# A change to a kernel

A Trainium2 kernel in raw Bass. Each change is traced through the code before it is run; then its result is given, and at the end why.

## The inputs

From the reference program:

~~~python
D_MODEL = 1024
BATCH = 1
SEQ = 1024
DEPTH = 1
GLA_HEADS = 4
GLA_DK = 64
GLA_DV = 128
GLA_KEY_W = GLA_HEADS * GLA_DK
GLA_VAL_W = GLA_HEADS * GLA_DV
GLA_GATE_RANK = 16
GLA_GATE_NORMALIZER = 16.0
GLA_CHUNK = 64
POOL_GROUPS = 4
POOL_WINDOWS = (2, 4, 8, 16)
POOL_W = D_MODEL // 2
POOL_GW = POOL_W // POOL_GROUPS
IN_WIDTHS = (GLA_KEY_W, GLA_KEY_W, GLA_VAL_W, GLA_VAL_W, GLA_GATE_RANK, POOL_W, D_MODEL, D_MODEL)
D_IN = sum(IN_WIDTHS)
N_GROUPS = 4
EXPERTS_PER_GROUP = 8
N_EXPERTS = N_GROUPS * EXPERTS_PER_GROUP
TOP_K_IN_GROUP = 2
D_EXPERT = 256
MOE_BLOCK = 128
NORM_EPS = 1e-6
MIX_WIDTH = D_MODEL
CONV_WIDTH = MIX_WIDTH // 2
ATTN_HEADS = 8
HEAD_DIM = (MIX_WIDTH - CONV_WIDTH) // ATTN_HEADS
ATTN_WIDTH = ATTN_HEADS * HEAD_DIM
CONV_K = 3
DILATED_CONFIGS = ((128, 1), (512, 4), (2048, 16))
Q_BLOCK = 128
NUM_BUCKETS = 32
MAX_DISTANCE = 1024
EPS = 1e-6
NEG = -1e30
_drawn_inputs = setup_inputs
def setup_inputs(seed=0):
    out = dict(first_inputs(seed))
    for name, value in second_inputs(seed + 1).items():
        if name != "x":
            out[name + "_2"] = value
    return out
def setup_inputs(seed=0):
    import zlib
    import numpy as np
    out = dict(_drawn_inputs(seed))
    spreads = {}
    factors = {'b_router_group': 7.763,
     'b_router_expert': 3.416,
     'conv_b_2': 8.0,
     'q_norm_w_2': 8.0,
     'k_norm_w_2': 8.0,
     'rel_bias_2': 3.091}
    for name, (base, spread) in spreads.items():
        noise = np.random.default_rng([zlib.crc32(name.encode()), seed]).standard_normal(out[name].shape)
        drawn = base * np.exp(spread * noise) if base else spread * noise
        out[name] = __import__('jax').numpy.asarray(drawn.astype(out[name].dtype))
    for name, factor in factors.items():
        out[name] = (out[name] * factor).astype(out[name].dtype)
    return out
~~~

## The kernel

This version passes the check below. Parts that the changes do not touch are left out, as marked.

~~~python
import numpy as np
import concourse.bass as bass
from concourse import mybir
F32 = mybir.dt.float32
F32R = mybir.dt.float32r
BF16 = mybir.dt.bfloat16
I32 = mybir.dt.int32
U32 = mybir.dt.uint32
ALU = mybir.AluOpType
ACTF = mybir.ActivationFunctionType
AX_X = mybir.AxisListType.X
P = 128
T = 1024
D = 1024
NT = T // P
KC = D // P
EPS = 1e-6
NEG = -1e30
NE = 32
# ... lines 20 to 23 left out
KB = 1024
NU = 64
TERMS = ((0, 0), (0, 1), (1, 0))
def constants():
# ... lines 28 to 30 left out
    same = (p[:, None] // 64) == (p[None, :] // 64)
# ... lines 32 to 43 left out
    order = ["ident", "cumtri", "blk", "upper", "ones", "inv", "iota", "base", "tok"]
    at, n = {}, 0
    for k in order:
        at[k] = (n, c[k].shape[1])
# ... lines 48 to 75 left out
class Count:
    def __init__(self, nc, name, step):
        self.sem = nc.alloc_semaphore(name)
# ... lines 79 to 82 left out
        self.name, self.pieces, self.sem, self.after = name, pieces, f"w{slot}", after
        self.landed = (self.sem, (name, len(pieces) - 1))
# ... lines 85 to 87 left out
class Kernel:
# ... lines 89 to 104 left out
    def sb(self, name, shape, dt, off):
        return self.nc.alloc_sbuf_tensor_at(name, shape, dt, offset=self.base + off)
# ... lines 107 to 111 left out
    def hit(self, name, key=None, step=1):
        if name not in self.count:
            self.count[name] = Count(self.nc, name, step)
        c = self.count[name]
        c.n += step
        if self.dry:
            c.value[key] = c.n
        assert key is None or c.value[key] == c.n, (name, key)
        return c.sem, step
    def dma(self, name, key=None):
        return self.hit(name, key, 16)
    def at(self, name, key=None):
        if self.dry:
            return None, 0
        return self.count[name].sem, self.count[name].value[key]
# ... lines 127 to 132 left out
    def bank(self, key, n=0):
        if key not in self.banks:
            while self.nbank % 8 + n > 8 or any(self.nbank % 8 + j in self.kept for j in range(n)):
                self.nbank += 1
            self.put(key, self.nbank % 8, n)
            self.nbank += n
        return self.banks[key]
    def put(self, key, b, n):
        if key not in self.banks:
# ... lines 142 to 145 left out
    def emptied(self, key):
        if self.dry:
            return []
        return [self.at(*self.empties[x]) if x in self.empties else
                self.at("act_emptied" if x in self.count["act_emptied"].value else "dve_emptied", x) for x in self.had[key]]
    def add_tile(self, name, pieces, slot, raw, hi, lo, after=None):
        self.tile[name] = Tile(self, name, pieces, slot, raw, hi, lo, after)
# ... lines 153 to 160 left out
    sb = k.sb
# ... lines 162 to 171 left out
    k.stat = sb("stat", [P, 96], F32, o + 6304)
# ... lines 173 to 181 left out
    k.x1d = k.dram("x1d", [T, D])
# ... lines 183 to 186 left out
def block_one(k):
    sb, a = k.sb, k.a
# ... lines 189 to 236 left out
    after = [("full", ends[19])] + [("full", ends[20])] * 3
# ... lines 238 to 295 left out
    k.bf = rt("bf", [1, 32])
    assert o <= 67 * KB
# ... lines 298 to 307 stand in the diff
    return w.rearrange("(p k) n -> p k n", p=P)
def experts(k):
    sb, a = k.sb, k.a
    order = [("g", 0), ("u", 0), ("g", 1), ("u", 1)]
    for e in range(NE):
        if e + 2 < NE:
            order += [("g", e + 2), ("u", e + 2)]
        order.append(("d", e))
    k.worder = order
    k.wat = {x: i for i, x in enumerate(order)}
# ... lines 318 to 331 stand in the diff
    for e in range(NE + 1):
        mine = []
        for _ in range(3):
            if n < len(order) and n - 5 <= (k.wat["g", e + 1] if e + 1 < NE else len(order)):
                mine.append(n)
                n += 1
        k.splits.append(mine)
# ... lines 339 to 350 stand in the diff
            pieces.append([(0, 8, 0, 128, w2[:, o1 + c * P:o1 + (c + 1) * P].rearrange("(k p) n -> p k n", p=P)),
                           (0, 8, 128, 256, w2[:, o2 + c * P:o2 + (c + 1) * P].rearrange("(k p) n -> p k n", p=P))])
# ... lines 353 to 356 left out
    ends += [("qk", 2 * j + 1) for j in range(4)] + [("vz", c, 7) for c in range(4)]
    k.b_ends = ends
    raw, hi, lo = part_bufs(k, "wB", [193 * KB, 169 * KB], [143 * KB, 159 * KB, 175 * KB], [151 * KB, 185 * KB, 183 * KB, 167 * KB])
    for i, p in enumerate(pieces):
        r = 1 if i % 2 and 3 <= i < 12 else 0
        place = {0: (2, 2), 1: (1, 3), 12: (0, 0), 13: (1, 3)}.get(i, (i % 2, i % 2))
# ... lines 363 to 377 stand in the diff
    k.H2 = (k.khi, k.klo)
# ... lines 379 to 391 left out
    k.vs = [sb(f"vs{i}", [P, 256], F32, o) for i, o in enumerate((203 * KB, 204 * KB, 12032, 13056))]
# ... lines 393 to 414 left out
def load_tile(k, sp, name):
    t = k.tile[name]
    for j, (k0, k1, c0, c1, src) in enumerate(t.pieces):
        sp.dma_start(t.raw[:, k0:k1, c0:c1], src).then_inc(*k.dma(t.sem, (name, j)))
def round_tile(k, act, name):
    t = k.tile[name]
    act.wait_ge(*(k.at("w_scaled", name) if name[0] == "B" else k.at(*t.landed)))
    if t.after:
        act.wait_ge(*k.at(*t.after))
    act.activation(t.hi[:, 0:t.kk, 0:t.cc], t.raw[:, 0:t.kk, 0:t.cc], ACTF.Copy).then_inc(*k.hit("w_hi", name))
def scale_tile(k, dve, name):
    t = k.tile[name]
    dve.wait_ge(*k.at(*t.landed))
    dve.tensor_tensor(t.raw[:], t.raw[:], fa(k.vecs[:, 24:25], [(1, 8), (0, 256)]), ALU.mult).then_inc(*k.hit("w_scaled", name))
def rest_tile(k, dve, name):
    t = k.tile[name]
    dve.wait_ge(*k.at("w_hi", name))
    dve.tensor_tensor(t.lo[:, 0:t.kk, 0:t.cc], t.raw[:, 0:t.kk, 0:t.cc], t.hi[:, 0:t.kk, 0:t.cc],
                      ALU.subtract).then_inc(*k.hit("w_lo", name))
def product_channels(k, pe, key, name, c0, X, nk, k0=0, parts=((0, 512), (512, 512))):
# ... lines 435 to 441 left out
def product_tokens(k, pe, key, name, lhs, order=tuple(range(KC))):
    t, bk = k.tile[name], k.bank(key, 1)
    for c in order:
        for j, (x, w) in enumerate(TERMS):
            ins = pe.matmul(k.ps[:, bk, 0:256], lhs(x, c), (t.hi, t.lo)[w][:, c, :],
                            start=(c == order[0] and j == 0), stop=(c == order[-1] and j == 2))
    return ins
# ... lines 449 to 470 left out
        pe.wait_ge(*k.at("w_lo", ("A", tile)))
# ... lines 472 to 477 left out
        pe.wait_ge(*k.at("w_lo", ("A", tile)))
# ... lines 479 to 541 left out
    key = ("inc", c4)
# ... lines 543 to 556 left out
        key = ("r", c, i)
# ... lines 558 to 581 left out
    key = ("pm", g)
# ... lines 583 to 590 left out
    key = ("st", i)
# ... lines 592 to 600 left out
    key = ("o", i)
# ... lines 602 to 619 left out
    key = ("ot", i)
# ... lines 621 to 646 left out
def tensor_out(k, pe):
    def out_proj(i, tt):
        key = ("op", i, tt)
        pe.wait_ge(*k.at("w_lo", ("O", tt)))
# ... lines 651 to 656 left out
        product_tokens(k, pe, key, ("O", tt), lhs).then_inc(*k.hit("full", key))
# ... lines 658 to 669 left out
    def rows(i):
        pe.wait_ge(*k.at("rows_vector", ("row_onehot", i)))
# ... lines 672 to 677 left out
    for i in range(NT + 1):
# ... lines 679 to 698 left out
        if i > 0:
# ... lines 700 to 703 left out
            ins.then_inc(*k.hit("logits", i - 1))
# ... lines 705 to 707 left out
    pe.wait_ge(*k.at("rows_vector", "counted"))
# ... lines 709 to 715 left out
def tensor_up(k, pe, q, s, parts):
    for c in range(KC):
        for j, (x, w) in enumerate(TERMS):
# ... lines 719 to 724 stand in the diff
    v = k.sgm[q][:].rearrange("p (f j) -> p j f", j=2)
    for j in range(2):
        ins = pe.transpose(k.ps[:, 4, j * P:(j + 1) * P], v[:, j, :], k.ident)
    return ins
def tensor_down(k, pe, q, parts):
    wv = [x[:].rearrange("p (j h q) n -> p j h (q n)", j=2, h=2) for x in parts]
    for half in range(2):
        for f in range(2):
            for j, (x, w) in enumerate(TERMS):
# ... lines 734 to 736 left out
def tensor_experts(k, pe):
    def turn(e):
        pe.wait_ge(*k.at(f"xg{e % 3}_in", e))
        if e > 1:
            pe.wait_ge(*k.at("xT_lo", e - 1))
        tensor_turn_rows(k, pe, e % 3, turned_bank(e)).then_inc(*k.hit("xg_turned", e))
    def up(e):
        q = e % 2
        pe.wait_ge(*k.at("xT_lo", e))
        if e >= 2:
            pe.wait_ge(*k.at("gated", e - 2))
        for s, kind in enumerate("gu"):
            t = k.tile[kind, e]
            pe.wait_ge(*k.at("w_lo", t.name))
            tensor_up(k, pe, q, s, (t.hi, t.lo)).then_inc(*k.hit("e_used", t.name))
# ... lines 752 to 758 left out
    def down(e):
# ... lines 760 to 764 left out
        pe.wait_ge(*k.at("w_lo", t.name))
        tensor_down(k, pe, e % 2, (t.hi, t.lo)).then_inc(*k.hit("e_used", t.name))
    pe.wait_ge(*k.at("dve_emptied", ("rows",)))
    pe.wait_ge(*k.at("rows_vector", "overflow_known"))
# ... lines 769 to 778 left out
    up(NE - 1)
    down(NE - 2)
# ... lines 781 to 788 stand in the diff
    ins.then_inc(*k.hit("o_tensor", "o_rows"))
    pe.wait_ge(*k.at("o_tables", "o_rows_known"))
# ... lines 791 to 806 left out
def tensor_last_norm(k, pe):
    def turn(i):
        key = ("hs", i)
        bk = k.bank(key, 2)
        for t in k.emptied(key):
            pe.wait_ge(*t)
        pe.wait_ge(*k.at("scaled", ("hs_scaled", i)))
# ... lines 814 to 832 stand in the diff
        for m in range(2):
            key = ("c", 2 * n + m)
            for t in k.bank(key, 2) * 0 or k.emptied(key):
                pe.wait_ge(*t)
            product_channels(k, pe, key, ("B", n), m * P, k.H2, KC).then_inc(*k.hit("full", key))
    for j in range(9):
        if j < 8:
            name, key = ("B", 8 + j // 2), ("qk", j)
            k.put(key, 2 * (j % 3), 2)
            for t in k.emptied(key):
                pe.wait_ge(*t)
            pe.wait_ge(*k.at("w_lo", name))
            product_channels(k, pe, key, name, (j % 2) * P, k.H2, KC).then_inc(*k.hit("full", key))
        if j > 0:
            key = ("ms", j - 1)
            bs = k.put(key, 6, 2)
            for t in k.emptied(key):
# ... lines 850 to 855 left out
    for c in range(2, 4):
        name = ("B", 12 + c)
        pe.wait_ge(*k.at("w_lo", name))
        for i in range(NT):
# ... lines 860 to 862 left out
            product_tokens(k, pe, key, name, lambda x, d: k.H2[x][:, d, i * P:(i + 1) * P]).then_inc(*k.hit("full", key))
# ... lines 864 to 1005 left out
def scalar_pre_decay(k, act, hf):
# ... lines 1007 to 1009 left out
    act.activation(flat(k.eb[:]), bps, ACTF.Exp, scale=1.0 / 16).then_inc(*k.hit("gate_scalar", ("decay", hf)))
    act.wait_ge(*k.at("gate_vector", ("end_gap", hf)))
    act.activation(k.e_[:], k.e_[:], ACTF.Exp, scale=1.0 / 16).then_inc(*k.hit("gate_scalar", ("end_decay", hf)))
    act.activation(k.a_[:], bps, ACTF.Exp, scale=-1.0 / 16).then_inc(*k.hit("act_emptied", ("b", hf)))
# ... lines 1014 to 1017 left out
def scalar_gla(k, act):
    def rows(c, i):
        key = ("r", c, i)
# ... lines 1021 to 1027 left out
    for i in range(NT):
# ... lines 1029 to 1035 left out
        for h in range(4):
            act.activation(k.osc[i % 2][:, h * P:(h + 1) * P], k.ps[:, ob + h % 2, (h // 2) * P:(h // 2 + 1) * P], ACTF.Square,
                           accum_out=k.stat[:, 16 + 4 * i + h:17 + 4 * i + h]).then_inc(*k.hit("squared", ("o_squared", (i, h))))
        act.wait_ge(*k.at("inverted", ("o_inverse", i)))
        s = k.stat[:, 16 + 4 * i:20 + 4 * i]
        act.activation(s, s, ACTF.Sqrt).then_inc(*k.hit("rooted", ("o_root", i)))
# ... lines 1042 to 1044 left out
    for g in range(4):
        if g == 2:
            scalar_split_o(k, act, NT - 1)
        key = ("pm", g)
        act.wait_ge(*k.at("full", key))
        bk = k.bank(key)
        act.activation(k.mhi[:, g, :], flat(k.ps[:, bk:bk + 2, :]), ACTF.Copy, scale=k.vecs[:, g:g + 1]).then_inc(*k.hit("hi_made", ("m_hi", g)))
# ... lines 1052 to 1055 left out
def scalar_branches(k, act):
    act.wait_ge(*k.at("dve_emptied", ("pm", 3)))
    for tt in range(4):
        if tt < 3:
            round_tile(k, act, ("A", 18 + tt))
        else:
            round_tile(k, act, ("O", 0))
# ... lines 1063 to 1065 left out
            act.activation(k.ghi[:, m, :], k.sg[0][m % 2][:], ACTF.Copy).then_inc(*k.hit("hi_made", ("merged_hi", m)))
def scalar_out(k, act):
# ... lines 1068 to 1073 stand in the diff
            if n >= 2:
                act.wait_ge(*k.at("logits", n - 2))
# ... lines 1076 to 1078 left out
        if i < NT:
            act.wait_ge(*k.at("dve_emptied", ("op", i, 3)))
            if i >= 2:
                act.wait_ge(*k.at("full", ("h2", i - 2)))
                act.wait_ge(*k.at(f"h2d{i % 2}_out", i - 2))
            act.wait_ge(*k.at("w_lo", ("O", 3)))
# ... lines 1085 to 1090 stand in the diff
        act.wait_ge(*k.at("xg_turned", e))
        if e >= 2:
            act.wait_ge(*k.at("e_used", ("u", e - 2)))
        bk = turned_bank(e)
        act.activation(k.xT[q][0][:], k.ps[:, bk:bk + 2, :].rearrange("p b (k t) -> p (b k) t", t=P), ACTF.Copy).then_inc(*k.hit("xT_hi", e))
    def gate(e):
        q = e % 2
        act.wait_ge(*k.at("e_used", ("u", e)))
# ... lines 1099 to 1101 left out
    def act_turned(e):
        q = e % 2
        act.wait_ge(*k.at("act_turned", e))
        if e >= 2:
# ... lines 1106 to 1126 stand in the diff
        for j, n in enumerate(k.splits[e]):
            if j == len(k.splits[e]) - 1 and e + 2 < NE:
                turned(e + 2)
            round_tile(k, act, k.worder[n])
        if e == NE - 2:
# ... lines 1132 to 1134 left out
            round_tile(k, act, ("B", 12))
            down(e)
        elif e == NE - 1:
            act_turned(e)
            round_tile(k, act, ("B", 13))
# ... lines 1140 to 1144 left out
            if e >= 1:
                down(e - 1)
# ... lines 1147 to 1154 stand in the diff
    act.wait_ge(*k.at("o_tensor", ("o_turned", j)))
    act.activation(k.xT[0][0][:], k.ps[:, 0:2, :].rearrange("p b (k t) -> p (b k) t", t=P), ACTF.Copy).then_inc(*k.hit("o_scalar", ("o_xT_hi", j)))
# ... lines 1157 to 1159 left out
    act.activation(k.aT[0][0][:], k.ps[:, 4, 0:256].rearrange("p (j t) -> p j t", j=2), ACTF.Copy).then_inc(*k.hit("o_scalar", ("o_aT_hi", j)))
    act.wait_ge(*k.at("o_tensor", ("o_down", j)))
# ... lines 1162 to 1184 stand in the diff
        act.wait_ge(*k.at("full", ("hs", i)))
        bk = k.bank(("hs", i))
        act.activation(k.khi[:, :, i * P:(i + 1) * P], k.ps[:, bk:bk + 2, :].rearrange("p b (k t) -> p (b k) t", t=P),
                       ACTF.Copy).then_inc(*k.hit("hi_made", ("hs_hi", i)))
# ... lines 1189 to 1203 stand in the diff
    values(NT - 1)
def take_tokens(k, act, c, i, n):
    key = ("vz", c, i)
    if n >= 4:
        act.wait_ge(*k.at(f"vz{n % 4}_out", n - 4))
# ... lines 1209 to 1212 left out
def scalar_project2(k, act):
# ... lines 1214 to 1219 left out
    for c in range(4):
        round_tile(k, act, ("B", 2 * c + 1))
# ... lines 1222 to 1224 left out
        round_tile(k, act, ("B", 2 * c + 2))
# ... lines 1226 to 1233 left out
    for j in range(9):
        if j < 8:
            if j % 2 == 0:
                round_tile(k, act, ("B", 9 + j // 2 if j < 6 else 14))
# ... lines 1238 to 1240 left out
            act.activation(k.sq[:], src, ACTF.Square).then_inc(*k.hit("qk_squared", j))
        if j > 0:
# ... lines 1243 to 1246 left out
            act.activation(k.rs[:], src, ACTF.Sqrt, bias=k.vecs[:, 23:24]).then_inc(*k.hit("act_emptied", ("ms", n)))
# ... lines 1248 to 1250 left out
            round_tile(k, act, ("B", 15))
        for i in range(NT):
            take_tokens(k, act, c, i, 8 * c + i)
def scalar_attention(k, act):
    act.wait_ge(*k.at("full", ("vz", 3, 7)))
    t = k.tile["C", 0]
    for u in range(NU + 6):
# ... lines 1258 to 1268 left out
        if 48 <= u < 56:
            if u == 48:
                act.wait_ge(*k.at(t.sem, (t.name, 0)))
# ... lines 1272 to 1402 left out
    key = ("inc", c4)
# ... lines 1404 to 1438 left out
        key = ("pm", g)
# ... lines 1440 to 1455 left out
def vector_gla_out(k, dve, i):
    dve.wait_ge(*k.at("squared", ("o_squared", (i, 3))))
# ... lines 1458 to 1487 left out
def vector_out(k, dve):
    def take(i, tt):
        key = ("op", i, tt)
# ... lines 1491 to 1495 left out
    for i in range(1, 4):
        rest_tile(k, dve, ("O", i))
# ... lines 1498 to 1503 left out
    for i in range(NT + 1):
        if i < NT:
            take(i, 1)
# ... lines 1507 to 1512 stand in the diff
            rstd(k, dve, k.stat[:, 48 + i:49 + i], 1.0 / D, ("h2_inverse", i))
# ... lines 1514 to 1516 left out
            dve.scalar_tensor_tensor(k.h2[i % 2][:], k.x1[:, i, :], k.stat[:, 48 + i:49 + i], k.g2b[:], ALU.mult,
# ... lines 1518 to 1521 left out
def vector_route(k, dve, i):
# ... lines 1523 to 1527 left out
    dve.wait_ge(*k.at("logits", i))
# ... lines 1529 to 1551 left out
def vector_rank(k, dve, i):
# ... lines 1553 to 1562 left out
    dve.tensor_scalar(k.rowhot[:, i % 2, 1, :], k.cs("iota"), k.rank[:, i, 1:2], None, ALU.is_equal).then_inc(*k.hit("rows_vector", ("row_onehot", i)))
def vector_rows(k, dve):
# ... lines 1565 to 1573 left out
    dve.tensor_copy(k.row3[:, 0:3], k.rtok[:, 0:3]).then_inc(*k.hit("rows_vector", "first_rows"))
    dve.tensor_tensor(k.rowi[:, 0:NE], k.rtok[:], k.none_i[:], ALU.add).then_inc(*k.hit("rows_vector", "gather_rows"))
# ... lines 1576 to 1581 left out
    dve.tensor_copy(k.ovi[:, 16:17], k.bf[:, 0:1]).then_inc(*k.hit("rows_vector", "count_known"))
    dve.tensor_copy(k.total[:], tot).then_inc(*k.hit("rows_vector", "overflow_known"))
# ... lines 1584 to 1633 left out
def vector_experts(k, dve):
# ... lines 1635 to 1637 left out
    def turned(e):
        q = e % 2
        dve.wait_ge(*k.at("xT_hi", e))
        bk = turned_bank(e)
        dve.tensor_tensor(k.xT[q][1][:], k.ps[:, bk:bk + 2, :].rearrange("p b (k t) -> p (b k) t", t=P), k.xT[q][0][:],
                          ALU.subtract).then_inc(*k.hit("xT_lo", e))
# ... lines 1644 to 1647 left out
    def act_turned(e):
        q = e % 2
        dve.wait_ge(*k.at("aT_hi", e))
# ... lines 1651 to 1667 stand in the diff
        for j, n in enumerate(k.splits[e]):
            if j == len(k.splits[e]) - 1 and e + 2 < NE:
                turned(e + 2)
            rest_tile(k, dve, k.worder[n])
# ... lines 1672 to 1674 left out
            scale_tile(k, dve, ("B", 12))
            scale_tile(k, dve, ("B", 13))
            gate(e + 1)
            down(e)
        elif e == NE - 1:
            act_turned(e)
            rest_tile(k, dve, ("B", 12))
# ... lines 1682 to 1696 left out
    rest_tile(k, dve, ("B", 13))
    scale_tile(k, dve, ("B", 0))
# ... lines 1699 to 1706 stand in the diff
        dve.tensor_tensor(k.olo_w[s][:], k.oraw[s % 2][:], k.ohi_w[s][:], ALU.subtract).then_inc(*k.hit("o_vector", ("o_w_lo", (j, s))))
# ... lines 1708 to 1716 left out
    dve.tensor_copy(k.ya[0][:, 512:1024], k.ps[:, 6, :]).then_inc(*k.hit("o_vector", ("o_ya_second", j)))
    dve.wait_ge(*k.at("o_ya_out", j))
def vector_last_norm(k, dve):
# ... lines 1720 to 1722 left out
    def first(i):
        q = i % 2
        dve.wait_ge(*k.at(f"x{i}", "sum"))
        dve.wait_ge(*k.at(f"yg0{q}_in", i))
        dve.scalar_tensor_tensor(k.xr[i][:], k.yg[0][q][:], k.wgt[:, i, 0:1], k.xr[i][:], ALU.mult,
                                 ALU.add).then_inc(*k.hit("combined", (i, 0)))
    def second(i):
# ... lines 1730 to 1732 left out
        if i >= 2:
            dve.wait_ge(*k.at("squared", ("x2_squared", i - 2)))
            dve.wait_ge(*k.at("x2_gained", i - 2))
        dve.scalar_tensor_tensor(k.ug[q][:], k.yg[1][q][:], k.wgt[:, i, 1:2], k.xr[i][:], ALU.mult,
                                 ALU.add).then_inc(*k.hit("combined", (i, 1)))
        dve.wait_ge(*k.at("combined", (i, 1)))
        if i == 0:
            dve.wait_ge(*k.at("gfb_in"))
        dve.tensor_tensor(k.xr[i][:], k.ug[q][:], k.gfb[:], ALU.mult).then_inc(*k.hit("x2_gained", i))
    def norms(i):
        s1, s2, both = k.stat[:, 64 + 2 * i:65 + 2 * i], k.stat[:, 65 + 2 * i:66 + 2 * i], k.stat[:, 64 + 2 * i:66 + 2 * i]
        dve.wait_ge(*k.at("squared", ("ug_squared", i)))
        dve.wait_ge(*k.at("squared", ("x2_squared", i)))
# ... lines 1746 to 1748 left out
    def turned(i):
        bk = k.bank(("hs", i))
        dve.wait_ge(*k.at("hi_made", ("hs_hi", i)))
        dve.tensor_tensor(k.klo[:, :, i * P:(i + 1) * P], k.ps[:, bk:bk + 2, :].rearrange("p b (k t) -> p (b k) t", t=P),
                          k.khi[:, :, i * P:(i + 1) * P], ALU.subtract).then_inc(*k.hit("dve_emptied", ("hs", i)))
    first(0)
    second(0)
    first(1)
# ... lines 1757 to 1767 stand in the diff
def vector_project2(k, dve):
    def V(ins):
# ... lines 1770 to 1782 left out
    for c in range(4):
        rest_tile(k, dve, ("B", 2 * c + 1))
        scale_tile(k, dve, ("B", 2 * c + 2))
# ... lines 1786 to 1793 left out
        rest_tile(k, dve, ("B", 2 * c + 2))
        if c > 0:
            scale_tile(k, dve, ("B", 2 * c + 3))
# ... lines 1797 to 1805 left out
            scale_tile(k, dve, ("B", 3))
# ... lines 1807 to 1813 left out
            rest_tile(k, dve, ("B", 9 + j // 2 if j < 6 else 14))
            if j < 6:
                scale_tile(k, dve, ("B", 10 + j // 2 if j < 4 else 14))
# ... lines 1817 to 1833 left out
    scale_tile(k, dve, ("B", 15))
    rest_tile(k, dve, ("B", 15))
def vector_attention(k, dve):
# ... lines 1837 to 1845 left out
    for u in range(NU + 6):
# ... lines 1847 to 1880 left out
        if 49 <= u <= 56:
# ... lines 1882 to 1884 left out
            if c == 7:
                ins.then_inc(*k.hit("w_lo", t.name))
# ... lines 1887 to 1895 left out
def vector_final(k, dve):
    dve.wait_ge(*k.at("attended", NU - 1))
    for tt in range(4):
        if tt < 3:
            rest_tile(k, dve, ("C", tt + 1))
        for i in range(NT):
# ... lines 1902 to 1907 left out
            dve.scalar_tensor_tensor(k.ost[q][:], k.x3[tt % 2][:, i, :], k.stat[:, 64 + 2 * i:65 + 2 * i], k.ps[:, k.bank(key), 0:256],
                                     ALU.mult, ALU.add).then_inc(*k.hit("dve_emptied", key))
def gpsimd_first(k, pool):
    pool.wait_ge(*k.at("dve_emptied", ("bias",)))
    pool.dma_start(k.gad, k.ex[:]).then_inc(*k.dma("gad_out"))
    pool.wait_ge(*k.at("full", ("u", 3)))
    for j in range(16):
        pool.wait_ge(*k.at("act_emptied", ("gate", j)))
        pool.dma_start(k.sgd[j * P:(j + 1) * P, :], k.stage[j % 2][:]).then_inc(*k.dma(f"sg{j % 2}_out", j))
    for i in range(NT):
        pool.wait_ge(*k.at("scaled", ("h2_scaled", i)))
        pool.dma_start(k.h2d[i * P:(i + 1) * P, :], k.h2[i % 2][:]).then_inc(*k.dma(f"h2d{i % 2}_out", i))
def gpsimd_gather(k, pool, s, rows):
    return pool.indirect_dma_start(k.xg[s][:], None, k.h2d, bass.IndirectOffsetOnAxis(rows, 0), bounds_check=T - 1, oob_is_err=False)
def gpsimd_scatter(k, pool, q, block):
    return pool.indirect_dma_start(k.y2d, bass.IndirectOffsetOnAxis(k.rowy[:, block:block + 1], 0), k.ya[q][:], None,
                                   bounds_check=2 * T - 1, oob_is_err=False)
def gpsimd_experts(k, pool):
    def gather(e):
        pool.wait_ge(*k.at("xg_turned", e - 3))
        gpsimd_gather(k, pool, e % 3, k.rowi[:, e:e + 1]).then_inc(*k.dma(f"xg{e % 3}_in", e))
    def scatter(e):
# ... lines 1930 to 1937 stand in the diff
    for e in range(3):
        gpsimd_gather(k, pool, e, k.row3[:, e:e + 1]).then_inc(*k.dma(f"xg{e}_in", e))
    pool.wait_ge(*k.at("rows_vector", "gather_rows"))
    pool.wait_ge(*k.at("dve_emptied", ("rows",)))
    pool.wait_ge(*k.at("rows_vector", "overflow_known"))
    gather(3)
    gather(4)
    for e in range(NE + 1):
        if e + 5 < NE:
# ... lines 1947 to 1954 stand in the diff
    gpsimd_gather(k, pool, 0, k.rowi[:, NE + j:NE + j + 1]).then_inc(*k.dma("o_xg_in", j))
    pool.wait_ge(*k.at("o_scalar", ("o_ya_first", j)))
    pool.wait_ge(*k.at("o_vector", ("o_ya_second", j)))
    gpsimd_scatter(k, pool, 0, NE + j).then_inc(*k.dma("o_ya_out", j))
    pool.wait_ge(*k.at("o_ya_out", j))
def store_tokens(k, pool, c, i, n):
    pool.wait_ge(*k.at("act_emptied", ("vz", c, i)))
    dst = (k.vd if c < 2 else k.zd)[i * P:(i + 1) * P, (c % 2) * 256:(c % 2) * 256 + 256]
    pool.dma_start(dst, k.vs[n % 4][:]).then_inc(*k.dma(f"vz{n % 4}_out", n))
def gpsimd_second(k, pool):
# ... lines 1965 to 1967 left out
    for c in range(4):
        pool.wait_ge(*k.at("hi_made", ("yc_hi", c)))
        pool.wait_ge(*k.at("conv_vector", ("yc_lo", c)))
        pool.dma_start(k.ycd[0, c * P:(c + 1) * P, :], k.yh[:].bitcast(F32)).then_inc(*k.dma("yh_out", c))
        pool.dma_start(k.ycd[1, c * P:(c + 1) * P, :], k.yl[:].bitcast(F32)).then_inc(*k.dma("yl_out", c))
# ... lines 1973 to 1975 left out
    pool.wait_ge(*k.at("full", ("vz", 3, 7)))
# ... lines 1977 to 1981 left out
    for tt in range(4):
        for i in range(NT):
            q, n = i % 4, 8 * tt + i
            pool.wait_ge(*k.at("dve_emptied", ("f", tt, i)))
            pool.dma_start(k.out[i * P:(i + 1) * P, tt * 256:tt * 256 + 256], k.ost[q][:]).then_inc(*k.dma(f"out{q}", n))
    for q in range(4):
        pool.wait_ge(*k.at(f"out{q}", 28 + q))
def sync_first(k, sp):
    a = k.a
    for i in range(4):
        sp.dma_start(k.xt[i][:], a["x"][i * P:(i + 1) * P, :]).then_inc(*k.dma(f"x{i}", "in"))
    load_tile(k, sp, ("A", 0))
    for i in range(4, NT):
        sp.dma_start(k.xt[i][:], a["x"][i * P:(i + 1) * P, :]).then_inc(*k.dma(f"x{i}", "in"))
# ... lines 1996 to 2006 left out
    for j, (dst, src) in enumerate(small):
        sp.dma_start(dst, src, allow_slow_non_contiguous=j in (3, 4, 5, 10)).then_inc(*k.dma("small_in", j))
    for j, (dst, src) in enumerate(((k.oh, a["c_onehot"]), (k.ex, a["c_extra"]), (k.rb2, a["rel_bias_2"]))):
        sp.dma_start(dst[:], src).then_inc(*k.dma("relin_in", j))
    for i in range(1, 19):
        sp.wait_ge(*k.at("w_lo", ("A", i - 1)))
        load_tile(k, sp, ("A", i))
def sync_branches(k, sp):
    def gates(m):
        for s in range(2):
# ... lines 2017 to 2019 left out
            sp.dma_start(k.sg[s][m % 2][:], k.sgd[j * P:(j + 1) * P, :]).then_inc(*k.dma(f"sgl{s}{m % 2}_in", m))
# ... lines 2021 to 2025 left out
    for tt in range(4):
        if tt < 2:
            sp.wait_ge(*k.at("w_lo", ("A", 18 + tt)))
            load_tile(k, sp, ("A", 19 + tt))
        if tt == 3:
            load_tile(k, sp, ("O", 0))
            sp.wait_ge(*k.at("w_lo", ("A", 20)))
            load_tile(k, sp, ("O", 1))
# ... lines 2034 to 2038 left out
    for i in range(NT):
        sp.dma_start(k.x1[:, i, :], k.a["x"][i * P:(i + 1) * P, :]).then_inc(*k.dma(f"x{i}", "res"))
    for i in range(2, 4):
        sp.wait_ge(*k.at("w_lo", ("O", i - 2)))
        load_tile(k, sp, ("O", i))
    sp.wait_ge(*k.at("lo_made", ("merged_lo", 7)))
    sp.dma_start(k.wr[:], k.a["w_router"].rearrange("(k p) n -> p k n", p=P)).then_inc(*k.dma("router_in", 0))
    sp.dma_start(k.brb[:], k.a["b_router"].partition_broadcast(P)).then_inc(*k.dma("router_in", 1))
    sp.dma_start(k.g2b[:], k.a["norm2_g"].partition_broadcast(P)).then_inc(*k.dma("router_in", 2))
# ... lines 2048 to 2078 stand in the diff
        sp.wait_ge(*k.at("o_tables", "slots_known"))
    ereg = k.nc.values_load(k.ovi[0:1, j:j + 1], engines=(sp.engine,), min_val=0, max_val=NE - 1) if not k.dry else 0
    for s, kind in enumerate("gud"):
        if s == 2:
            sp.wait_ge(*k.at("o_vector", ("o_w_lo", (j, 0))))
        w = k.wsrc[kind][bass.ds(ereg, 1), :, :].rearrange("o d n -> (o d) n")
        sp.dma_start(k.oraw[s % 2][:], w_view(kind, w)).then_inc(*k.dma(f"o_w{s}_in", j))
    sp.wait_ge(*k.at("o_ya_out", j))
def sync_second(k, sp):
# ... lines 2088 to 2102 stand in the diff
        sp.wait_ge(*k.at("scaled", ("hs_scaled", i)))
    load_tile(k, sp, ("B", 1))
    sp.wait_ge(*k.at("w_lo", ("B", 1)))
    load_tile(k, sp, ("B", 2))
    sp.wait_ge(*k.at("full", k.b_ends[1]))
    load_tile(k, sp, ("B", 3))
    for n in range(4, 12):
        sp.wait_ge(*k.at("w_lo", ("B", n - 2)))
        load_tile(k, sp, ("B", n))
    for n in (14, 15):
        sp.wait_ge(*k.at("w_lo", ("B", 10 if n == 14 else 14)))
        load_tile(k, sp, ("B", n))
# ... lines 2115 to 2117 left out
    for h in range(8):
        sp.dma_start(k.tb[h][:, 0:256], bass.AP(k.gad.tensor, h * nb + 1, [[1, 4], [4, 32], [1, 256]])).then_inc(*k.dma(f"tb{h}_in", 0))
        sp.dma_start(k.tb[h][:, 256:736], bass.AP(k.gad.tensor, h * nb + NGA + 1, [[0, 4], [1, 32], [1, 480]])).then_inc(*k.dma(f"tb{h}_in", 1))
    sp.wait_ge(*k.at("full", k.b_ends[14]))
    for q in range(4):
        sp.wait_ge(*k.at(f"vz{q}_out", 12 + q))
    sp.dma_start(k.va[64:128, 0, :], k.vd[0:64, :]).then_inc(*k.dma("va_in", 0))
    sp.dma_start(k.va8[0:64, :], k.vd[T - 64:T, :]).then_inc(*k.dma("va_in", 1))
    sp.dma_start(k.va[:, 1:8, :], k.vd[64:T - 64, :].rearrange("(c p) n -> p c n", p=P)).then_inc(*k.dma("va_in", 2))
    for c in range(2):
        sp.dma_start(k.vc[:].rearrange("q (r c) n -> q r c n", c=2)[:, :, c, :],
                     k.vd[512 * c:512 * c + 512, :].rearrange("(q r) n -> q r n", r=4)).then_inc(*k.dma("vc_in", c))
    sp.wait_ge(*k.at("full", ("vz", 3, 7)))
    for q in range(4):
        sp.wait_ge(*k.at(f"vz{q}_out", 28 + q))
    def z_load(blk):
        sp.dma_start(k.zr[blk % 2][:], bass.AP(k.zd.tensor, blk * P * 512, [[512, 4], [2048, 32], [1, 512]])).then_inc(*k.dma(f"zr{blk % 2}_in", blk))
    z_load(0)
    z_load(1)
    for u in range(NU + 5):
# ... lines 2138 to 2140 left out
        if u == NU - 1:
            sp.wait_ge(*k.at("biased", u))
            for c in range(4):
                for s in range(2):
                    sp.dma_start(k.yc[:, s, :, 256 * c:256 * c + 256].bitcast(F32),
                                 k.ycd[s, :, 256 * c:256 * c + 256].rearrange("(k p) t -> p k t", p=P)).then_inc(*k.dma(f"yc{c}_in", s))
# ... lines 2147 to 2151 left out
    def x3_load(tt):
        sp.dma_start(k.x3[tt % 2][:], k.x2d[:, tt * 256:tt * 256 + 256].rearrange("(i p) d -> p i d", p=P)).then_inc(*k.dma(f"x3l{tt % 2}_in", tt))
# ... lines 2154 to 2156 left out
    for tt in range(2):
        sp.wait_ge(*k.at("w_lo", ("C", tt)))
# ... lines 2159 to 2229 left out
    pe, act, dve, pool, sp = nc.tensor, nc.scalar, nc.vector, nc.gpsimd, nc.sync
# ... lines 2231 to 2259 left out
    at, table, mask, onehot, extra = constants()
# ... lines 2261 to 2281 left out
    at, arr = arrays_of({k: np.asarray(v) for k, v in inputs.items()})
# ... lines 2283 to 2286 left out
~~~

## The check

Each version is built for the chip and then run in the instruction-level simulator with its race detector on. The run must end, and the outputs must be finite and agree with the reference within bounds. A version can fail by a data race, a semaphore race, a deadlock, NaN or inf, wrong values, a read of memory that it has not written, or a refusal by the build. The simulator fills memory that was never written with NaN and refuses most reads of bytes that still belong to an earlier tile.

## Change 1, to the kernel above

~~~diff
--- before.py
+++ after.py
@@ -298,10 +298,10 @@
     o = 51 * KB
     k.inrow = rt("inrow", [P, 16, P])
     assert o <= 59 * KB
-    o = 87 * KB
+    o = 79 * KB
     k.inblk = rt("inblk", [P, 16, NOV])
     k.be = rt("be", [1, 16, 32])
-    assert o <= 91 * KB
+    assert o <= 83 * KB
 def w_view(kind, w):
     if kind == "d":
         return w.rearrange("(p j) (q n) -> p (j q) n", j=2, n=256)
@@ -318,14 +318,12 @@
     k.wsrc = {"g": a["w_exp_gate"], "u": a["w_exp_up"], "d": a["w_exp_down"]}
     slots = [111 * KB, 143 * KB, 159 * KB, 175 * KB, 95 * KB]
     k.eraw, k.ehi, k.elo = part_bufs(k, "wE", [x * KB for x in (15, 23, 31, 39, 127, 135, 67, 87)], slots, [x + 8 * KB for x in slots])
-    land = [k.sb(f"wE_first{i}", [P, 8, 256], F32, x + 8 * KB) for i, x in enumerate(slots)]
+    land = k.sb("wE_first", [P, 8, 256], F32, slots[0] + 8 * KB)
     for i, (kind, e) in enumerate(order):
-        k.add_tile((kind, e), [(0, 8, 0, 256, w_view(kind, k.wsrc[kind][e]))], (i - 5) % 8, k.eraw[(i - 5) % 8] if i >= 5 else land[i],
-                   k.ehi[i % 5], k.elo[i % 5], ("e_used", order[i - 5]) if i >= 5 else None)
-        if i < 5:
-            sem = "w_pair" if i < 2 else "w_three"
-            k.tile[kind, e].sem, k.tile[kind, e].landed = sem, (sem, (order[1 if i < 2 else 4], 0))
-    k.oraw = [k.eraw[2], k.eraw[3]]
+        free = ("e_used", order[i - 5]) if i >= 5 else ("full", ("op", NT - 1, 0 if i == 0 else 3))
+        k.add_tile((kind, e), [(0, 8, 0, 256, w_view(kind, k.wsrc[kind][e]))], (i - 1) % 8 if i else "first", k.eraw[(i - 1) % 8] if i else land,
+                   k.ehi[i % 5], k.elo[i % 5], free)
+    k.oraw = [k.eraw[6], k.eraw[7]]
     k.ohi_w = [k.ehi[0], k.ehi[4], k.sb("wE_hi_o", [P, 8, 256], F32R, 127 * KB)]
     k.olo_w = [k.elo[0], k.elo[4], k.sb("wE_lo_o", [P, 8, 256], F32R, 135 * KB)]
     k.splits, n = [], 5
@@ -339,12 +337,12 @@
     assert n == len(order)
     k.xg = [sb(f"xg{i}", [P, D], F32, 47 * KB + i * 4 * KB) for i in range(3)]
     k.xT = [[sb(f"xT{x}{i}", [P, KC, P], F32R, (59, 191)[i] * KB + x * 4 * KB) for x in range(2)] for i in range(2)]
-    k.ya = [sb(f"ya{i}", [P, D], F32, 199 * KB + i * 4 * KB) for i in range(2)]
+    k.ya = [sb(f"ya{i}", [P, D], F32, x * KB) for i, x in enumerate((199, 203, 75))]
     k.sgm = [sb(f"sgm{i}", [P, 256], F32, 79 * KB + i * KB) for i in range(2)]
     k.aT = [[sb(f"aT{x}{i}", [P, 2, P], F32R, 81 * KB + (2 * i + x) * KB) for x in range(2)] for i in range(2)]
 def block_two(k):
     sb, w2, order = k.sb, k.a["w_in_2"], k.worder
-    k.gfb = sb("gfb", [P, D], F32, 75 * KB)
+    k.gfb = sb("gfb", [P, D], F32, 55 * KB)
     pieces = []
     for c in range(4):
         for o1, o2 in ((0, 1024), (512, 1536)):
@@ -363,15 +361,14 @@
         free = {0: None, 1: ("full", ("vz", 1, 7)), 2: ("full", ("vz", 1, 7)), 3: ("full", ends[1]), 12: ("e_used", order[-5]),
                 13: ("e_used", order[-4]), 14: ("full", ends[10]), 15: ("full", ends[11])}.get(i, ("full", ends[i - 2]))
         if i in (12, 13, 0):
-            n = len(order) - 5 + (12, 13, 0).index(i)
+            n = len(order) - 1 + (12, 13, 0).index(i)
             slot, here = n % 8, k.eraw[n % 8]
         else:
             slot, here = 3 - 2 * r, raw[r]
         k.add_tile(("B", i), p, slot, here, hi[place[0]], lo[place[1]], ("e_used", order[-3]) if i == 0 else free)
-    k.xr = [sb(f"xr{i}", [P, D], F32, x * KB) for i, x in enumerate((15, 19, 23, 27, 67, 71, 191, 195))]
-    k.yg = [[sb(f"yg{j}{i}", [P, D], F32, 31 * KB + (2 * j + i) * 4 * KB) for i in range(2)] for j in range(2)]
+    k.xr = [sb(f"xr{i}", [P, D], F32, x * KB) for i, x in enumerate((31, 35, 39, 43, 67, 71, 191, 195))]
+    k.yg = [[sb(f"yg{j}{i}", [P, D], F32, 15 * KB + (2 * i + j) * 4 * KB) for i in range(2)] for j in range(2)]
     k.hs = [sb(f"hs{i}", [P, D], F32, 47 * KB + i * 4 * KB) for i in range(2)]
-    k.junk = sb("junk", [P, D], F32, 55 * KB)
     k.ug = [sb(f"ug{i}", [P, D], F32, 59 * KB + i * 4 * KB) for i in range(2)]
     k.khi = sb("khi", [P, KC, T], F32R, 79 * KB)
     k.klo = sb("klo", [P, KC, T], F32R, 111 * KB)
@@ -719,6 +716,8 @@
             ins = pe.matmul(k.ps[:, 2 + q, s * 256:s * 256 + 256], k.xT[q][x][:, c, :], parts[w][:, c, :],
                             start=(c == 0 and j == 0), stop=(c == KC - 1 and j == 2))
     return ins
+def ya_out(e):
+    return f"ya{e % 3}_out"
 def turned_bank(e):
     return 5 if e == 1 else 0
 def tensor_turn_act(k, pe, q):
@@ -781,8 +780,7 @@
     turn_act(NE - 1)
     down(NE - 1)
 def tensor_overflow_rows(k, pe):
-    pe.wait_ge(*k.at("ya0_out", NE - 2))
-    pe.wait_ge(*k.at("ya1_out", NE - 1))
+    pe.wait_ge(*k.at(ya_out(NE - 1), NE - 1))
     pe.wait_ge(*k.at("o_tables", "slots_known"))
     for n in range(16):
         ins = pe.matmul(k.ps[:, 0, 0:NOV], k.inrow[:, n, :], k.inblk[:, n, :], start=(n == 0), stop=(n == 15))
@@ -814,19 +812,19 @@
         for c in range(KC):
             ins = pe.transpose(k.ps[:, bk + c // 4, (c % 4) * P:(c % 4 + 1) * P], k.hs[i % 2][:, c * P:(c + 1) * P], k.ident)
         ins.then_inc(*k.hit("full", key))
-    def values(i):
+    def values(c, i):
         pe.wait_ge(*k.at("dve_emptied", ("hs", i)))
-        for c in range(2):
-            name, key = ("B", 12 + c), ("vz", c, i)
-            pe.wait_ge(*k.at("w_lo", name))
-            for t in k.bank(key, 1) * 0 or k.emptied(key):
-                pe.wait_ge(*t)
-            product_tokens(k, pe, key, name, lambda x, d: k.H2[x][:, d, i * P:(i + 1) * P]).then_inc(*k.hit("full", key))
+        name, key = ("B", 12 + c), ("vz", c, i)
+        pe.wait_ge(*k.at("w_lo", name))
+        for t in k.bank(key, 1) * 0 or k.emptied(key):
+            pe.wait_ge(*t)
+        product_tokens(k, pe, key, name, lambda x, d: k.H2[x][:, d, i * P:(i + 1) * P]).then_inc(*k.hit("full", key))
     turn(0)
     for i in range(NT):
+        values(0, i)
         if i + 1 < NT:
             turn(i + 1)
-        values(i)
+        values(1, i)
 def tensor_project2(k, pe):
     for n in range(8):
         pe.wait_ge(*k.at("w_lo", ("B", n)))
@@ -1068,6 +1066,8 @@
     for i in range(1, 4):
         round_tile(k, act, ("O", i))
     for i in range(NT + 1):
+        if i == NT:
+            round_tile(k, act, k.worder[1])
         if i > 0:
             n = i - 1
             act.wait_ge(*k.at("full", ("h2", n)))
@@ -1085,6 +1085,8 @@
             act.activation(k.h2[i % 2][:], k.x1[:, i, :], ACTF.Square, accum_out=k.stat[:, 48 + i:49 + i]).then_inc(*k.hit("squared", ("h2_squared", i)))
             act.wait_ge(*k.at("inverted", ("h2_inverse", i)))
             act.activation(k.stat[:, 48 + i:49 + i], k.stat[:, 48 + i:49 + i], ACTF.Sqrt).then_inc(*k.hit("rooted", ("h2_root", i)))
+            if i == 3:
+                round_tile(k, act, k.worder[0])
 def scalar_experts(k, act):
     def turned(e):
         q = e % 2
@@ -1106,21 +1108,18 @@
             act.wait_ge(*k.at("e_used", ("d", e - 2)))
         act.activation(k.aT[q][0][:], k.ps[:, 4, 0:256].rearrange("p (j t) -> p j t", j=2), ACTF.Copy).then_inc(*k.hit("aT_hi", e))
     def down(e):
-        q = e % 2
+        q = e % 3
         act.wait_ge(*k.at("e_used", ("d", e)))
-        if e >= 2:
-            act.wait_ge(*k.at(f"ya{q}_out", e - 2))
+        if e >= 3:
+            act.wait_ge(*k.at(ya_out(e - 3), e - 3))
         act.activation(k.ya[q][:, 0:512], k.ps[:, 5, :], ACTF.Copy).then_inc(*k.hit("ya_first", e))
-    for n in range(2):
+    for n in (2, 3):
         round_tile(k, act, k.worder[n])
     act.wait_ge(*k.at("route_vector", ("routed", NT - 1)))
     act.activation(k.gx[:], k.gx[:], ACTF.Exp).then_inc(*k.hit("route_scalar", "group_exp"))
     act.activation(k.w12[:, 1, :], k.w12[:, 1, :], ACTF.Exp).then_inc(*k.hit("route_scalar", "expert_exp"))
-    act.wait_ge(*k.at("logits", NT - 1))
-    for n in range(2, 5):
-        round_tile(k, act, k.worder[n])
-    act.wait_ge(*k.at("rows_vector", "overflow_known"))
     turned(0)
+    round_tile(k, act, k.worder[4])
     turned(1)
     gate(0)
     for e in range(NE + 1):
@@ -1147,8 +1146,7 @@
     round_tile(k, act, ("B", 0))
 def scalar_overflow(k, act, j):
     if j == 0:
-        act.wait_ge(*k.at("ya0_out", NE - 2))
-        act.wait_ge(*k.at("ya1_out", NE - 1))
+        act.wait_ge(*k.at(ya_out(NE - 1), NE - 1))
     for s in range(3):
         act.wait_ge(*k.at(f"o_w{s}_in", j))
         act.activation(k.ohi_w[s][:], k.oraw[s % 2][:], ACTF.Copy).then_inc(*k.hit("o_scalar", ("o_w_hi", (j, s))))
@@ -1162,23 +1160,21 @@
     act.activation(k.ya[0][:, 0:512], k.ps[:, 5, :], ACTF.Copy).then_inc(*k.hit("o_scalar", ("o_ya_first", j)))
     act.wait_ge(*k.at("o_ya_out", j))
 def scalar_last_norm(k, act):
-    def square(i):
+    def squares(i):
         act.wait_ge(*k.at("combined", (i, 1)))
-        if i > 0:
-            act.wait_ge(*k.at("squared", ("ug_squared", i - 1)))
-        act.activation(k.junk[:], k.ug[i % 2][:], ACTF.Square, scale=1.0 / 32,
+        if i >= 2:
+            act.wait_ge(*k.at("full", ("hs", i - 2)))
+        act.activation(k.hs[i % 2][:], k.ug[i % 2][:], ACTF.Square, scale=1.0 / 32,
                        accum_out=k.stat[:, 64 + 2 * i:65 + 2 * i]).then_inc(*k.hit("squared", ("x2_squared", i)))
-    def square_gained(i):
         act.wait_ge(*k.at("x2_gained", i))
         act.wait_ge(*k.at("squared", ("x2_squared", i)))
-        act.activation(k.junk[:], k.xr[i][:], ACTF.Square, scale=1.0 / 32,
+        act.activation(k.hs[i % 2][:], k.xr[i][:], ACTF.Square, scale=1.0 / 32,
                        accum_out=k.stat[:, 65 + 2 * i:66 + 2 * i]).then_inc(*k.hit("squared", ("ug_squared", i)))
     def scaled(i):
         act.wait_ge(*k.at("inverted", ("x3_inverse", i)))
         s = k.stat[:, 64 + 2 * i:66 + 2 * i]
         act.activation(s, s, ACTF.Sqrt).then_inc(*k.hit("rooted", ("x3_root", i)))
-        if i >= 2:
-            act.wait_ge(*k.at("full", ("hs", i - 2)))
+        act.wait_ge(*k.at("squared", ("ug_squared", i)))
         act.wait_ge(*k.at("rooted", ("x3_root", i)))
         act.activation(k.hs[i % 2][:], k.xr[i][:], ACTF.Copy, scale=k.stat[:, 65 + 2 * i:66 + 2 * i]).then_inc(*k.hit("scaled", ("hs_scaled", i)))
     def turned(i):
@@ -1189,15 +1185,14 @@
     def values(i):
         for c in range(2):
             take_tokens(k, act, c, i, 2 * i + c)
-    square(0)
-    square_gained(0)
+    act.activation(k.stat[:, 95:96], k.stat[:, 48:49], ACTF.Sqrt)
+    squares(0)
     scaled(0)
     for i in range(NT):
         if i + 1 < NT:
-            square(i + 1)
+            squares(i + 1)
         turned(i)
         if i + 1 < NT:
-            square_gained(i + 1)
             scaled(i + 1)
         if i > 0:
             values(i - 1)
@@ -1507,6 +1502,10 @@
             take(i, 2)
         if i >= 2:
             vector_rank(k, dve, i - 2)
+        if i == 4:
+            rest_tile(k, dve, k.worder[0])
+        if i == NT:
+            rest_tile(k, dve, k.worder[1])
         if i < NT:
             take(i, 3)
             dve.wait_ge(*k.at("squared", ("h2_squared", i)))
@@ -1651,17 +1650,15 @@
         dve.tensor_tensor(k.aT[q][1][:], k.ps[:, 4, 0:256].rearrange("p (j t) -> p j t", j=2), k.aT[q][0][:],
                           ALU.subtract).then_inc(*k.hit("aT_lo", e))
     def down(e):
-        q = e % 2
+        q = e % 3
         dve.wait_ge(*k.at("e_used", ("d", e)))
-        if e >= 2:
-            dve.wait_ge(*k.at(f"ya{q}_out", e - 2))
+        if e >= 3:
+            dve.wait_ge(*k.at(ya_out(e - 3), e - 3))
         dve.tensor_copy(k.ya[q][:, 512:1024], k.ps[:, 6, :]).then_inc(*k.hit("ya_second", e))
-    rest_tile(k, dve, k.worder[0])
-    rest_tile(k, dve, k.worder[1])
+    rest_tile(k, dve, k.worder[2])
     turned(0)
-    rest_tile(k, dve, k.worder[2])
+    rest_tile(k, dve, k.worder[3])
     turned(1)
-    rest_tile(k, dve, k.worder[3])
     rest_tile(k, dve, k.worder[4])
     gate(0)
     for e in range(NE + 1):
@@ -1699,8 +1696,7 @@
     rest_tile(k, dve, ("B", 0))
 def vector_overflow(k, dve, j):
     if j == 0:
-        dve.wait_ge(*k.at("ya0_out", NE - 2))
-        dve.wait_ge(*k.at("ya1_out", NE - 1))
+        dve.wait_ge(*k.at(ya_out(NE - 1), NE - 1))
         vector_overflow_rows(k, dve)
     for s in range(3):
         dve.wait_ge(*k.at("o_scalar", ("o_w_hi", (j, s))))
@@ -1757,11 +1753,11 @@
     norms(0)
     second(1)
     for i in range(NT):
-        turned(i)
         if i + 2 < NT:
             first(i + 2)
         if i + 1 < NT:
             norms(i + 1)
+        turned(i)
         if i + 2 < NT:
             second(i + 2)
     scale_tile(k, dve, ("B", 1))
@@ -1930,8 +1926,8 @@
         pool.wait_ge(*k.at("ya_first", e))
         pool.wait_ge(*k.at("ya_second", e))
         if e > 0:
-            pool.wait_ge(*k.at(f"ya{(e - 1) % 2}_out", e - 1))
-        gpsimd_scatter(k, pool, e % 2, e).then_inc(*k.dma(f"ya{e % 2}_out", e))
+            pool.wait_ge(*k.at(ya_out(e - 1), e - 1))
+        gpsimd_scatter(k, pool, e % 3, e).then_inc(*k.dma(ya_out(e), e))
     for i in (6, 7):
         pool.wait_ge(*k.at(f"h2d{i % 2}_out", i))
     pool.wait_ge(*k.at("rows_vector", "first_rows"))
@@ -1947,8 +1943,7 @@
             gather(e + 5)
         if e >= 1:
             scatter(e - 1)
-    pool.wait_ge(*k.at("ya0_out", NE - 2))
-    pool.wait_ge(*k.at("ya1_out", NE - 1))
+    pool.wait_ge(*k.at(ya_out(NE - 1), NE - 1))
 def gpsimd_overflow(k, pool, j):
     if j == 0:
         pool.wait_ge(*k.at("o_tables", "o_rows_known"))
@@ -2048,31 +2043,33 @@
     for i in range(NT):
         sp.wait_ge(*k.at("dve_emptied", ("op", i, 3)))
         sp.dma_start(k.x1d[i * P:(i + 1) * P, :], k.x1[:, i, :]).then_inc(*k.dma(f"x{i}", "x1"))
+        if i == 0:
+            load_tile(k, sp, k.worder[0])
         if i >= 3 and i % 2:
             early_tile(k, sp, i // 2 - 1)
 def early_tile(k, sp, j):
     for i in (2 * j, 2 * j + 1):
         sp.wait_ge(*k.at("scaled", ("h2_scaled", i)))
         sp.wait_ge(*k.at(f"x{i}", "x1"))
-    load_tile(k, sp, k.worder[5 + j])
+    load_tile(k, sp, k.worder[1 + j])
 def sync_experts(k, sp):
-    for n in range(5):
+    early_tile(k, sp, 3)
+    for n in (5, 6):
         load_tile(k, sp, k.worder[n])
-    for e in range(3):
+    for e in range(2):
         sp.wait_ge(*k.at(f"xg{e}_in", e))
-    early_tile(k, sp, 3)
-    sp.dma_start(k.gfb[:], k.a["norm_f_g"].partition_broadcast(P)).then_inc(*k.dma("gfb_in"))
     sp.wait_ge(*k.at("logits", NT - 1))
     names = k.worder + [("B", 12), ("B", 13), ("B", 0)]
-    for n in range(9, len(names)):
-        if n >= 13:
+    for n in range(7, len(names)):
+        if n >= 9:
             sp.wait_ge(*k.at("w_lo", names[n - 8]))
         load_tile(k, sp, names[n])
-    sp.wait_ge(*k.at("w_lo", ("d", NE - 2)))
-    for i in range(NT):
-        if i == 6:
-            sp.wait_ge(*k.at("e_used", ("u", NE - 1)))
-        sp.dma_start(k.xr[i][:], k.x1d[i * P:(i + 1) * P, :]).then_inc(*k.dma(f"x{i}", "sum"))
+    sp.wait_ge(*k.at("xT_lo", NE - 3))
+    sp.dma_start(k.gfb[:], k.a["norm_f_g"].partition_broadcast(P)).then_inc(*k.dma("gfb_in"))
+    sp.wait_ge(*k.at("w_lo", ("u", NE - 1)))
+    sum_load(k, sp, 0)
+def sum_load(k, sp, i):
+    sp.dma_start(k.xr[i][:], k.x1d[i * P:(i + 1) * P, :]).then_inc(*k.dma(f"x{i}", "sum"))
 def sync_overflow(k, sp, j):
     if j == 0:
         sp.wait_ge(*k.at("w_lo", ("B", 0)))
@@ -2088,15 +2085,19 @@
     def choices(i):
         for j in range(2):
             sp.dma_start(k.yg[j][i % 2][:], k.y2d[j * T + i * P:j * T + (i + 1) * P, :]).then_inc(*k.dma(f"yg{j}{i % 2}_in", i))
-    sp.wait_ge(*k.at("ya0_out", NE - 2))
-    sp.wait_ge(*k.at("ya1_out", NE - 1))
-    sp.wait_ge(*k.at("w_lo", ("B", 12)))
+    sp.wait_ge(*k.at(ya_out(NE - 1), NE - 1))
+    sp.wait_ge(*k.at("w_lo", ("B", 13)))
     choices(0)
+    sum_load(k, sp, 1)
+    sp.wait_ge(*k.at("w_lo", ("B", 0)))
     choices(1)
+    sum_load(k, sp, 2)
     for i in range(NT):
         sp.wait_ge(*k.at("x2_gained", i))
         if i + 2 < NT:
             choices(i + 2)
+        if i + 3 < NT:
+            sum_load(k, sp, i + 3)
         sp.dma_start(k.x2d[i * P:(i + 1) * P, :], k.xr[i][:]).then_inc(*k.dma(f"x{i}", "x2"))
     for i in (6, 7):
         sp.wait_ge(*k.at(f"x{i}", "x2"))
~~~

### Trace

1. Hunks in diff order.
- `inblk`/`be` move from 87 to 79 KB.
- Expert raws: tile 0 lands alone at 119 KB under semaphore `wfirst`; tile i≥1 uses `eraw[(i-1)%8]`. `oraw` becomes `eraw[6]`, `eraw[7]`. `free` is now set for tiles 0 to 4.
- `ya` gains a third buffer at 75 KB; `gfb` goes to 55 KB.
- B12, B13 and B0 raws are renumbered; `xr` and `yg` move; `junk` goes.
- `ya_out(e)` names `ya{e%3}_out`, replacing pairs of waits.
- `tensor_last_norm` interleaves `values(c, i)` with `turn`.
- Scalar and vector queues round and subtract `worder[0]` and `worder[1]` inside the out phase; scalar loses the `logits` and `overflow_known` waits.
- Last norm: squares write `hs`; a Sqrt writes `stat[:,95:96]`; vector `turned` moves after `norms`.
- Sync: earlier loads, a late `gfb` load, `sum_load`.

2. Raw slots. The `eraw` offsets are 15, 23, 31, 39, 127, 135, 67, 87 KB. Tile 1 gets 15, tile 4 gets 39, tile 5 gets 127, tile 8 gets 87. `early_tile(j)` loads `worder[1+j]`, so the same four buffers at 15 to 47 KB follow the same x1 and h2 waits. Tile 9 reuses tile 1's slot, and `if n >= 9: wait w_lo names[n-8]` names tile 1. Tile 95 (d31) is at 94%8=6, 67 KB. B12 is names[96], 95%8=7, 87 KB; `block_two` gives n=95, which agrees. B13 takes 15 and B0 takes 23. Each semaphore therefore has one load in flight.

3. Can the early rounds deadlock? Scalar at i=3 rounds `worder[0]`, waiting for `("op",7,0)` and the load that sync issues after `("op",0,3)`. Vector's loop takes only tt 1, 2 and 3, with earlier lines left out, which fits all tt=0 products coming first; the tensor order itself is left out. Vector subtracts it at i=4, after giving `h2_inverse` 3, so scalar reaches its round. At i=8 scalar rounds tile 1 before h2 of 7; its load follows `early_tile(0)`, whose inputs are from tokens 0 and 1. No loop forms. Both `w_hi` and `w_lo` then run in order 0, 1, 2, 3, 4.

4. Loads of tiles 5 and 6 at 127 and 135 KB now precede the `logits` wait. Is something still there? The out-phase buffer map is left out. What is printed: `early_tile(3)` waits for h2_scaled 7 and x7 stored. No printed line puts a live reader at 127 to 143 KB. Tiles 7 and 8 remain after `logits`.

5. Removed scalar waits. `turned(0)` writes `xT[0]` after `xg_turned`; the tensor queue waits for `overflow_known` before its expert sequence, and scalar waits for `routed` 7, which follows `logits` 7, before tile 4. Tiles 2 and 3 have the `("op",7,3)` wait through `t.after`. Vector: rest 2, turned 0, rest 3, turned 1, rest 4; scalar: 2, 3, turned 0, round 4, turned 1. Each wait has its increment earlier in the other queue.

6. Three `ya` buffers. Expert 3 writes `ya[0]` after `ya_out(0)`. Scatter e waits for scatter e-1, so `ya1_out` at 31 covers all earlier scatters. Expert 30 uses `ya0`, 29 uses `ya2`. The dropped second wait is implied. The buffer at 75 to 79 KB lies between `eraw[6]`, ending at 75, and `sgm` at 79.

7. `inblk` and `be` at 79 to 83 KB share `sgm` and `aT`. Vector's overflow code starts after `ya_out(31)`, which follows every expert's `down`; the table matmuls precede gathering and the new `aT`. B12's raw at 87 KB does not meet them. This closes on printed waits, apart from the body of `vector_overflow_rows`.

8. `gfb` at 55 to 59 KB. `xg[2]` is 55 to 59 KB; its last expert is 29, since 30 and 31 use slots 0 and 1. `xT_lo` at NE-3=29 follows tensor's reading of it, so the load is ordered. But `inrow`, [P,16,128], begins at 51 KB with the assert at 59, so at 4 bytes it also covers 55 to 59. If the overflow branch runs, vector fills `inrow` after `gfb` was loaded and before it is used, and nothing reloads `gfb`. That would be an unordered write against the DMA, or a wrong gain. Does it run? `count_known` and the per-block register load point to a runtime count, and the guard is left out. The path is fully serial (`o_ya_out` waited for by each engine), a form suited to rare use: 2048 assignments over 32 experts average 64 against 128 rows. Increased router biases make this less sure.

9. `xr` and `yg`. `sum_load(0)` fills 31 KB after `w_lo` of u31 (tile 92); 31 KB last held tile 91, 39 KB last held tile 92. `choices(0)` writes 15 to 23 after `w_lo` B13; `choices(1)` writes 23 to 31 after `w_lo` B0. `xr[4]` at 67 is loaded at i=1, long after d31. x1d was stored and waited for in `early_tile`. `oraw` at 67 and 87 avoids `xr[0]`, already loaded.

10. Last norm order. Scalar i=0: squares 1, turned 0, scaled 1; i=1: squares 2 (waits for full hs 0), turned 1, scaled 2, values 0. Vector i=0: first 2, norms 1, turned 0, second 2. Norms 1 needs squares 1, which scalar runs before turned 0. Middle i=4: first 6 needs `sum_load(6)`, issued by sync at i=3 after x2_gained 3; norms 5 needs squares 5, needing second 5 from vector i=3 and full hs 3. At i=7 only turned remains. `hs` writes are chained by x2_squared, then ug_squared in `scaled`.

11. PSUM there: hs0 banks 0-1, vz(0,0) 2, hs1 3-4, vz(1,0) 5, vz(0,1) 6, hs2 0-1, vz(1,1) 2, vz(0,2) 3, hs3 4-5. Bank 2's reuse needs scalar values 0, given at i=1 after scaled 2, which tensor does not block. hs3 needs bank 5, emptied in the same call. The Trainium skill on PSUM says engines must be kept apart by bank × quadrant; `emptied` waits for the holders listed in `had[key]`.

12. The added Sqrt reads `stat[:,48:49]`, written long before, and writes column 95; the printed last-norm columns end at 79. Both operands are legal SBUF columns.

13. Weighing: every unconditional chain closes. The one defect seen is `gfb` under `inrow`, met only if an expert exceeds 128 rows; it would show as a race first. The riskiest unconditional access is the `gfb` load, closed by the wait on `xT_lo` 29. A pass is forecast, with doubt left for the overflow branch and the unseen contents of 127 to 143 KB.

Verdict before the run: it passes the check (chance of passing: 64 in 100).

### Result

The version passed the check.

## Why change 1 passed

A near version failed with a data race:

~~~text
RaceCondition: Single-core race (core 0)
WRITE(xr0_228) without proper synchronization with prior op WRITE(wE_raw2_183) that updates w2 to 192, but this WRITE only waited on w2 >= 176. Both are SDMA packets (numbered per (queue, engine) ring, over the whole run, in the order their producers registered them): prior is packets on HWDGE queue of SP (qSPDynamicHW) engines 0,1,2,3,4,5,6,7,8,9,10,11,12,13,14,15 (#179 on engine 0); current is packets on HWDGE queue of SP (qSPDynamicHW) engines 0,1,2,3,4,5,6,7,8,9,10,11,12,13,14,15 (#189 on engine 0): same ring (engine 0), but no packet from #179 up to (not including) #189 carries DMB or WB, [cut]
[cut]
~~~

From that version to this one:

~~~diff
--- before.py
+++ after.py
@@ -2065,6 +2065,7 @@
             sp.wait_ge(*k.at("w_lo", names[n - 8]))
         load_tile(k, sp, names[n])
-    sp.wait_ge(*k.at("xg_turned", NE - 3))
+    sp.wait_ge(*k.at("xT_lo", NE - 3))
     sp.dma_start(k.gfb[:], k.a["norm_f_g"].partition_broadcast(P)).then_inc(*k.dma("gfb_in"))
+    sp.wait_ge(*k.at("w_lo", ("u", NE - 1)))
     sum_load(k, sp, 0)
 def sum_load(k, sp, i):
~~~

The riskiest spot is `sum_load(k, sp, 0)`, which now writes `xr[0]` at 31 KB, inside `eraw[2]` (31 to 39 KB). The last weight tile there is number 91, ("g", 31), because (91-1)%8 = 2.

Tiles 3, 11, ..., 91 are twelve loads of 16 on `w2`, so the last one brings it to 192.

The sync loop's last trip is n = 98 and waits for `w_lo` of `names[90]`. That covers tile 83, which is `w2` 176, but not tile 91.

The near version went from that loop to `sum_load` with only the `xg_turned` 29 wait and the `gfb` load between. Its message says exactly this: `WRITE(xr0_228)` against `WRITE(wE_raw2_183)` "that updates w2 to 192", while "only waited on w2 >= 176".

The passing version adds `sp.wait_ge(*k.at("w_lo", ("u", NE - 1)))`. Tile 92's `w_lo` follows tile 91's on the vector queue. Tile 91's subtraction follows its `w_hi`, which follows its landing. So the old load has landed and its readers are done.

The rule comes from the message and from the Trainium skill's page "DMA: Bandwidth & Descriptors": two DMAs on the same ring that write the same bytes are not ordered by the ring (the message finds no barrier packet between them), and the ordering a kernel author has for them is the completion semaphore.

The same hunk also swaps `xg_turned` 29 for `xT_lo` 29 before the `gfb` load. The message does not concern that load.

On a chip. No chip run of this version is shown, and a pass in the simulator leaves that open.

The trace in hindsight. The forecast was right. Step 9 decided it: "`sum_load(0)` fills 31 KB after `w_lo` of u31 (tile 92); 31 KB last held tile 91" is correct on recount.

Step 13 calls the `gfb` load "the riskiest unconditional access", but the near run raced at `xr0`.

Step 4 rested on the left-out map of 127 to 143 KB. Step 11's bank numbers assume a start at bank 0, which is not printed. The pass confirms neither the map nor the numbers; it shows only that the simulator run met no fault there.

Step 8's fault, `inrow` over `gfb` at 55 to 59 KB on overflow, still stands in the passing version as far as it is printed. `sync_overflow` does not reload `gfb`, but the guard, the driver and the lines that fill `inrow` are left out. Whether that path ran is not shown.

To carry over. When a buffer is moved onto a rotating set of DMA landing slots, find the last tile in that slot and check that the new load's waits cover every consumer of that tile; the loop's final wait may stop one tile short.
